# A change to a kernel

A Trainium2 kernel in Tile for eight cores. Each change is traced through the code before it is run; then its result is given, and at the end why.

## The inputs

From the reference program:

~~~python
D_MODEL = 1024
BATCH = 1
SEQ = 1024
DEPTH = 2
CTX_LEN = 256
GRID_W = 64
N_MIXERS = 2
EPS = 1e-6
FN_EXPAND = 2
FN_WIDTH = FN_EXPAND * D_MODEL
FN_GROUPS = 8
FN_GROUP_DIM = FN_WIDTH // FN_GROUPS
DN_HEADS = 8
DN_DK = 128
DN_DV = 256
DN_QK_WIDTH = DN_HEADS * DN_DK
DN_V_WIDTH = DN_HEADS * DN_DV
DN_QKV_WIDTH = 2 * DN_QK_WIDTH + DN_V_WIDTH
DN_PROJ_WIDTH = DN_QKV_WIDTH + DN_V_WIDTH + 4 * DN_HEADS
DN_CONV = 3
DN_CHUNK = 64
N_FOURIER_LAYERS = (DEPTH + 1) // 2
N_DELTA_LAYERS = DEPTH // 2
kernel_name = "hybrid_fourier_gdn_prefix_backbone"
_drawn_inputs = setup_float32
def setup_float32(seed: int = 0) -> dict:
    key = jax.random.key(0)
    ks = jax.random.split(key, 20)
    f32 = jnp.float32
    D = D_MODEL
    nrm = lambda k, shape, s: jax.random.normal(k, shape, f32) * s
    log_dt = jax.random.uniform(ks[15], (N_DELTA_LAYERS, 2, DN_HEADS), f32,
                                math.log(1e-3), math.log(1e-1))
    dt = jnp.exp(log_dt)
    return {
        "x": nrm(ks[0], (BATCH, SEQ, D), 1.0),
        "c": nrm(ks[1], (BATCH, D), 1.0),
        "ctx": nrm(ks[2], (BATCH, CTX_LEN, D), 1.0),
        "c_ctx": nrm(ks[3], (D,), 1.0),
        "mod_w": nrm(ks[4], (DEPTH, D, 3 * D), 0.5 * D ** -0.5),
        "mod_b": nrm(ks[5], (DEPTH, 3 * D), 0.01),
        "norm_g": 1.0 + nrm(ks[6], (DEPTH, D), 0.01),
        "final_g": 1.0 + nrm(ks[7], (D,), 0.01),
        "fn_w_in": nrm(ks[8], (N_FOURIER_LAYERS, D, 2 * FN_WIDTH), D ** -0.5),
        "fn_w_grp": nrm(ks[9], (N_FOURIER_LAYERS, FN_GROUPS, FN_GROUP_DIM, FN_GROUP_DIM), FN_GROUP_DIM ** -0.5),
        "fn_w_out": nrm(ks[10], (N_FOURIER_LAYERS, FN_WIDTH, D), FN_WIDTH ** -0.5),
        "dn_w_in": nrm(ks[11], (N_DELTA_LAYERS, D, DN_PROJ_WIDTH), D ** -0.5),
        "dn_conv": nrm(ks[12], (N_DELTA_LAYERS, DN_CONV, DN_CONV, DN_QKV_WIDTH), 1.0 / DN_CONV),
        "dn_a_log": jnp.log(jax.random.uniform(ks[13], (N_DELTA_LAYERS, 2, DN_HEADS), f32, 1.0, 16.0)),
        "dn_dt_bias": dt + jnp.log(-jnp.expm1(-dt)),
        "dn_norm_g": 1.0 + nrm(ks[14], (N_DELTA_LAYERS, DN_DV), 0.01),
        "dn_w_out": nrm(ks[16], (N_DELTA_LAYERS, DN_V_WIDTH, D), DN_V_WIDTH ** -0.5),
    }
def setup_float32(seed=0):
    import zlib
    import numpy as np
    out = dict(_drawn_inputs(seed))
    spreads = {}
    factors = {'ctx': 29.168,
     'c_ctx': 29.956,
     'mod_b': 5.865,
     'norm_g': 8.0,
     'final_g': 34.193,
     'dn_norm_g': 59.831}
    for name, (base, spread) in spreads.items():
        noise = np.random.default_rng([zlib.crc32(name.encode()), seed]).standard_normal(out[name].shape)
        drawn = base * np.exp(spread * noise) if base else spread * noise
        out[name] = __import__('jax').numpy.asarray(drawn.astype(out[name].dtype))
    for name, factor in factors.items():
        out[name] = (out[name] * factor).astype(out[name].dtype)
    return out
def setup_inputs():
    return {k: jnp.asarray(v).astype(jnp.bfloat16) for k, v in setup_float32(0).items()}
~~~

## The kernel

This version passes the check below. Parts that the changes do not touch are left out, as marked.

~~~python
import itertools
from contextlib import ExitStack
import ml_dtypes
import numpy as np
import concourse.bass as bass
from concourse.replica_groups import PhysicalAddress, get_dma_mask_from_physical, logical_to_physical_core_id
from concourse import mybir
from concourse.kernels.custom_comms.mesh import (
    tile_mesh_allgather_device as allgather,
    tile_mesh_alltoall_device as alltoall,
)
F32 = mybir.dt.float32
BF = mybir.dt.bfloat16
# ... lines 14 to 17 left out
GROUPS = [list(range(8))]
EPS = 1e-6
# ... lines 20 to 28 left out
def constants():
# ... lines 30 to 32 left out
    le = (i[:, None] <= i[None]).astype(np.float64)
    ge = (i[:, None] >= i[None]).astype(np.float64)
    eye = np.eye(128)
    one = np.ones((128, 128))
# ... lines 37 to 48 left out
    ev = 2 * np.pi * ((l * 2 * a) % 1024) / 1024
# ... lines 50 to 57 left out
class Evac:
# ... lines 59 to 69 left out
    def copy(self, out, in_, n, scale=None, eng=None):
        if self.pick(n, eng) == "a":
            if scale is None:
                self.scalar.copy(out, in_)
            else:
                self.scalar.activation(out, in_, AF.Copy, scale=scale)
        elif scale is None:
            self.vector.tensor_copy(out, in_)
        else:
            self.vector.tensor_scalar(out, in_, scale, None, op0=ALU.mult)
# ... lines 80 to 84 left out
class Tables:
    def __init__(self, tc, scalar):
        self.tc, self.scalar, self.cur, self.users = tc, scalar, None, []
    def after(self, ins, name):
        self.tc.add_manual_dep(
            ins, name, mybir.DependencyInfo(mybir.DependencyClass.NoSync, mybir.DependencyReason.DATA), reason="table")
    def load(self, name):
        p = self.scalar.preload_act_table_set(name)
        for u in self.users:
            self.after(p.ins, u)
        self.cur, self.users = p.ins.name, []
# ... lines 96 to 111 left out
def kernel(tc, ins, outs):
    nc = tc.nc
    pid = nc.sync.partition_id()
    P, T, V, S = nc.gpsimd, InOrder(tc, nc.tensor), InOrder(tc, nc.vector), InOrder(tc, nc.scalar)
    ev = Evac(S, V)
    tb = Tables(tc, S)
    load = nc.sync.dma_start
# ... lines 119 to 123 left out
    with ExitStack() as stack:
        cst = stack.enter_context(tc.sbuf_pool(name="cst", bufs=1))
        ps = stack.enter_context(tc.psum_pool(name="ps", bufs=8))
        def bank(dt=F32, tag="b"):
            return ps.tile([128, 512 if dt == F32 else 1024], dt, name=tag, tag=tag, bufs=4)
        cb = cst.tile([128, cb_np.shape[1]], BF, name="cb")
        identf = cst.tile([128, 128], F32, name="identf")[:]
# ... lines 131 to 138 left out
        V.memset(eps_t[:], EPS)
        eps = eps_t[:, 0:1]
        tb.load(LOGEXP)
        def rsqrt(out, in_, tmp, scale):
            tb.act(tmp, in_, AF.Ln, scale=scale, bias=eps)
            tb.act(out, tmp, AF.Exp, scale=-0.5)
# ... lines 145 to 151 left out
        l0 = tc.sbuf_pool(name="l0", bufs=1)
# ... lines 153 to 160 left out
        hT = p0.tile([128, 8, 160], F32, name="hT")
# ... lines 162 to 168 left out
        load(out=cb[:, 0:128], in_=cb_d[:, 0:128])
        load(out=xs[:, 0, :], in_=ins["x"][0, bass.ds(pid * 128, 128), :])
        load(out=xs[0:32, 1, :], in_=ins["ctx"][0, bass.ds(pid * 32, 32), :])
        S.dma_start(out=vrow[0:8, :], in_=ins["c"][0].rearrange("(r p) -> r p", p=128))
        S.dma_start(out=vrow[8:16, :], in_=ins["c_ctx"][:].rearrange("(r p) -> r p", p=128))
        S.dma_start(out=vrow[16:32, :], in_=ins["norm_g"][:, :].rearrange("l (r p) -> (l r) p", p=128))
        S.dma_start(out=vrow[32:38, :], in_=ins["mod_b"][:, :].rearrange("l (r p) -> (l r) p", p=128))
        mw = [p0.tile([128, 8, 384], BF, name="mw")] * 2
        load(out=mw[0][:], in_=ins["mod_w"][0].rearrange("(k p) n -> p k n", p=128))
        w0 = p0.tile([128, 8, 2, 256], BF, name="w0")
        wi = ins["fn_w_in"][0].rearrange("(k p) n -> p k n", p=128)
        load(out=w0[:, :, 0, :], in_=wi[:, :, bass.ds(pid * 256, 256)])
        load(out=w0[:, :, 1, :], in_=wi[:, :, bass.ds(pid * 256 + 2048, 256)])
# ... lines 182 to 184 left out
        def behind(d, first, why):
            for x in d:
                tc.add_manual_dep(x.ins, first.name, mybir.DependencyInfo(
                    mybir.DependencyClass.Sync, mybir.DependencyReason.DATA), reason=why)
        def more_loads(first):
            d = []
            d.append(load(out=dfc[:], in_=dfc_d[:, :, :, :]))
            d.append(load(out=wg[:], in_=ins["fn_w_grp"][0, 0].rearrange("(k p) n -> p k n", p=128)))
            d.append(load(out=cb[:, 128:], in_=cb_d[:, 128:]))
            d.append(load(out=dft[:].rearrange("p l a b c -> p l (a b c)"), in_=dft_d[:, :, :]))
            d.append(load(out=mw[1][:], in_=ins["mod_w"][1].rearrange("(k p) n -> p k n", p=128)))
            wo = ins["fn_w_out"][0].rearrange("(r m p) n -> p r m n", p=128, m=2)
            for mt in range(2):
                for q in range(2):
                    d.append(load(out=wo0[:, 4 * q:4 * q + 4, mt, :], in_=wo[:, 4 * q:4 * q + 4, mt, :]))
            d += [
                load(out=wab[:], in_=wd[:, :, 6144:6176]),
                load(out=al[:, 0:2], in_=ins["dn_a_log"][0, :, 0].partition_broadcast(128)),
                load(out=al[:, 2:4], in_=ins["dn_dt_bias"][0, :, 0].partition_broadcast(128)),
                load(out=crow[0:9, :], in_=cw[:, bass.ds(pid * 128 + 1024, 128)]),
                load(out=w1[:, :, 0:128], in_=wd[:, :, bass.ds(pid * 128 + 1024, 128)]),
                load(out=w1[:, :, 128:256], in_=wd[:, :, bass.ds(pid * 128, 128)]),
                load(out=w1[:, :, 256:512], in_=wd[:, :, bass.ds(pid * 256 + 2048, 256)]),
                load(out=w1[:, :, 512:768], in_=wd[:, :, bass.ds(pid * 256 + 4096, 256)]),
            ]
            for ct, col in enumerate((pid * 128, pid * 256 + 2048, pid * 256 + 2176)):
                for j in range(4):
                    d.append(load(out=crow2[12 * ct + 3 * j:12 * ct + 3 * j + 3, :].rearrange("y (x c) -> y x c", x=3),
                                  in_=ins["dn_conv"][0][:, :, bass.ds(col + 32 * j, 32)]))
            behind(d, first, 'behind the gather')
            P.tensor_copy(identf, ident)
            P.memset(wb[:], 0.0)
            P.tensor_copy(wb[:, 128:160], ident[0:32, 0:32])
        w1 = cst.tile([128, 8, 768], BF, name="w1")
        wab = cst.tile([128, 8, 32], BF, name="wab")
        crow = p0.tile([9, 128], BF, name="crow")
# ... lines 221 to 238 stand in the diff
        nT = [p0.tile([128, 8, 2, 160], BF, name=f"nT{j}") for j in range(4)]
        sct = cst.tile([128, 16], BF, name="sct")
        vT = cst.tile([128, 38], F32, name="vT")
        ms = [cst.tile([128, 6], F32, name=f"ms{l}") for l in range(2)]
        def modulation(l):
            mb = bank()
            for t in range(3):
# ... lines 246 to 248 left out
            V.tensor_tensor(ms[l][:].rearrange("p (t c) -> p t c", c=2), mb[:, 0:6].rearrange("p (t c) -> p t c", c=2),
                            vT[:, 32 + 3 * l:35 + 3 * l].unsqueeze(2).to_broadcast([128, 3, 2]), op=ALU.add)
        def modulation_in(l):
            m = moda[l][:].rearrange("p r (t c) -> p (r t) c", c=2)
            for cnd in range(2):
                V.scalar_tensor_tensor(scl[l][:, cnd, :], m[:, 8:16, cnd], 1.0, vT[:, 16 + 8 * l:24 + 8 * l],
                                       op0=ALU.add, op1=ALU.mult)
# ... lines 256 to 260 left out
        with tc.collective(replica_groups=GROUPS, shared_outs=[t[:] for t in nT] + [moda[0][:]], sems=5) as cc:
            V.memset(ss[:], 1.0)
            S.activation(junk[:, 0, 0:512], xs[:, 0, 0:512], AF.Square, accum_out=ss[:, 0:1])
            V.scalar_tensor_tensor(junk[:, 1, 0:512], xs[:, 0, 512:1024], 1.0, xs[:, 0, 512:1024], op0=ALU.mult, op1=ALU.mult,
                                   accum_out=ss[:, 1:2])
            S.activation(junk[0:32, 0, 512:1024], xs[0:32, 1, 0:512], AF.Square, accum_out=ss[0:32, 2:3])
            V.scalar_tensor_tensor(junk[0:32, 1, 512:1024], xs[0:32, 1, 512:1024], 1.0, xs[0:32, 1, 512:1024], op0=ALU.mult,
                                   op1=ALU.mult, accum_out=ss[0:32, 3:4])
            V.tensor_tensor(ss[:, 4:6], ss[:, 0:4:2], ss[:, 1:4:2], op=ALU.add)
            rsqrt(ss[:, 6:8], ss[:, 4:6], ss[:, 4:6], 1.0 / 1024)
            for h in range(2):
                V.tensor_scalar(xn[:, 0, h * 512:(h + 1) * 512], xs[:, 0, h * 512:(h + 1) * 512], ss[:, 6:7], None, op0=ALU.mult)
                V.tensor_scalar(xn[0:32, 1, h * 512:(h + 1) * 512], xs[0:32, 1, h * 512:(h + 1) * 512], ss[0:32, 7:8], None, op0=ALU.mult)
            n0 = p0.tile([128, 8, 160], BF, name="n0")
            inc = []
            def send_n(j):
                tp = bank(BF)
                for k in range(2):
                    kk = 2 * j + k
                    T.transpose(tp[:, k * 160:k * 160 + 128], xn[:, 0, kk * 128:(kk + 1) * 128], ident)
                    T.transpose(tp[:, k * 160 + 128:k * 160 + 160], xn[0:32, 1, kk * 128:(kk + 1) * 128], ident[0:32, 0:32])
                ev.copy(n0[:, 2 * j:2 * j + 2, :].rearrange("p k t -> p (k t)"), tp[:, 0:320], 320, eng="ad"[j % 2])
                inc.append(cc.remote_dma_broadcast_einops(
                    nT[j][:].rearrange("p r k t -> p r (k t)"), n0[:, 2 * j:2 * j + 2, :].rearrange("p k t -> p (k t)"),
                    remote_sem=cc.sems[j], repeat="R p f -> S p R f"))
# ... lines 286 to 288 left out
            tb.load(SILU)
            tb.act(sct[:], vT[:, 0:16], AF.Silu)
            send_n(0)
            modulation(0)
            incm = cc.remote_dma_broadcast_einops(moda[0][:], ms[0][:], remote_sem=cc.sems[4], repeat="R p f -> S p R f")
            for j in range(1, 4):
                send_n(j)
            trigger = nc.cur_bb.bb.instructions[-1]
            cc.wait_inc(cc.sems[0], inc[0], acquire=[nT[0][:]])
            cc.wait_inc(cc.sems[4], incm, acquire=[moda[0][:]])
            for j in range(1, 4):
                cc.wait_inc(cc.sems[j], inc[j], acquire=[nT[j][:]])
# ... lines 301 to 304 left out
        for uz in range(2):
            for cnd in range(2):
                for k in range(8):
                    if uz and k % 2:
                        S.activation(ws[cnd][:, k, uz, :], w0[:, k, uz, :], AF.Copy, scale=scl[0][:, cnd, k:k + 1])
                    else:
                        V.tensor_scalar(ws[cnd][:, k, uz, :], w0[:, k, uz, :], scl[0][:, cnd, k:k + 1], None, op0=ALU.mult)
        bi = cst.tile([128, 2, 2, 2], F32, name="bi")
        def bias(uz, tag):
# ... lines 314 to 320 left out
            V.tensor_tensor(bi[:, uz, :, :], bi[:, uz, :, :], hl[:, :, 1, :], op=ALU.add)
# ... lines 322 to 335 left out
        for mt in range(2):
            ev.shift(u0[:, mt, :], ub[mt, 0][:], bi[:, 0, mt, 0:1], 512, eng="a")
            for pm_, op in ((0, ALU.add), (1, ALU.subtract)):
                V.scalar_tensor_tensor(uf[:, mt, pm_, :], ub[mt, 1][:], bi[:, 0, mt, 0:1], u0[:, mt, :], op0=ALU.add, op1=op)
# ... lines 340 to 376 left out
        def dft_ctx(mt):
            altb = bank()
            cbk = bank()
            for cs in range(2):
                for lt in range(2):
                    T.matmul(cbk[:, cs * 128:cs * 128 + 128],
                             lhsT=Ac[:, lt, cs * 256 + mt * 128:cs * 256 + (mt + 1) * 128],
                             rhs=dft[:, lt, cs, 0, 0:256:2], start=lt == 0, stop=lt == 1)
# ... lines 385 to 388 left out
            S.copy(qc[:, mt, :], cbk[:, 128:256])
            V.tensor_tensor(f[:, mt, 1024:1152], cbk[:, 0:128], qc[:, mt, :], op=ALU.subtract)
            V.tensor_tensor(f[:, mt, 1279:1152:-1], cbk[:, 1:128], qc[:, mt, 1:128], op=ALU.add)
            V.tensor_copy(f[:, mt, 1152:1153], altb[:, 1:2])
            V.tensor_copy(f[:, mt, 512:513], altb[:, 0:1])
            V.tensor_tensor(fz[mt][:, :, 128:160], f[:, mt, 1024:1280].rearrange("p (s t) -> p s t", s=8),
                            sz[:, mt, 1024:1280].rearrange("p (s t) -> p s t", s=8), op=ALU.mult)
        def dft_lat(mt):
            qb, pb = bank(), bank()
            for (dst, cs) in ((qb, 1), (pb, 0)):
                for par in range(2):
                    for lt in range(4):
                        T.matmul(dst[:, par * 256:(par + 1) * 256],
                                 lhsT=A[:, lt, par, cs * 256 + mt * 128:cs * 256 + (mt + 1) * 128],
                                 rhs=dft[:, lt, cs, par, :], start=lt == 0, stop=lt == 3)
            S.copy(qs[:, mt, :], qb[:])
# ... lines 405 to 407 left out
            V.tensor_tensor(f[:, mt, 1022:512:-2], pb[:, 1:256], qs[:, mt, 1:256], op=ALU.add)
            V.tensor_tensor(f[:, mt, 1023:512:-2], pb[:, 256:512], qs[:, mt, 256:512], op=ALU.add)
            for a in (0, 4):
                V.tensor_tensor(fz[mt][:, a:a + 4, 0:128], f[:, mt, 128 * a:128 * a + 512].rearrange("p (s t) -> p s t", t=128),
                                sz[:, mt, 128 * a:128 * a + 512].rearrange("p (s t) -> p s t", t=128), op=ALU.mult)
        modulation(1)
        allgather(tc, moda[1][:], ms[1][:], "R p f -> S p R f", replica_groups=GROUPS)
        with tc.collective(replica_groups=GROUPS, shared_outs=[fa[0][:], fa[1][:]], sems=2) as cc:
            incs = []
            for mt in range(2):
                dft_ctx(mt)
                dft_lat(mt)
                incs.append(cc.remote_dma_broadcast_einops(fa[mt][:], fz[mt][:], remote_sem=cc.sems[mt],
                                                           rearrange="R P S F -> S P R F"))
                if mt == 0:
# ... lines 423 to 425 left out
                    tb.load(LOGEXP)
# ... lines 427 to 434 left out
                    for i in range(9):
                        V.tensor_scalar(dg[:, i, :], ident, taps[:, i:i + 1], None, op0=ALU.mult)
                    V.tensor_tensor(sw[:], eye32[0:96, :].unsqueeze(1).to_broadcast([96, 36, 32]),
                                    taps[0:96, 16:52].unsqueeze(2).to_broadcast([96, 36, 32]), op=ALU.mult)
                    for k in range(8):
# ... lines 440 to 442 left out
                        ev.copy(xT[:, k, :], tp[:, 0:160], 160, eng="a")
            for mt in range(2):
                cc.wait_inc(cc.sems[mt], incs[mt], acquire=[fa[mt][:]])
        m1 = modulation_in(1)
        shb1 = split_shift(m1, "shb1")
        hs = xT
        ob = [bank(tag="b" if k < 4 else "f") for k in range(8)]
        for mt in range(2):
            for k in ((4, 5, 6, 7, 0, 1, 2, 3), range(8))[mt]:
# ... lines 452 to 454 left out
                if mt:
                    for cnd, a, e in ((0, 0, 128), (1, 128, 160)):
                        V.scalar_tensor_tensor(hT[:, k, a:e], ob[k][:, a:e], m0[:, 16 + k, cnd:cnd + 1], xT[:, k, a:e],
                                               op0=ALU.mult, op1=ALU.add)
                    S.activation(sq[:, k, :], hT[:, k, :], AF.Square)
                    S.activation(hs[:, k, 0:128], hT[:, k, 0:128], AF.Copy, scale=scl[1][:, 0, k:k + 1])
                    V.tensor_scalar(hs[:, k, 128:160], hT[:, k, 128:160], scl[1][:, 1, k:k + 1], None, op0=ALU.mult)
        ssb = bank()
        T.strict = True
# ... lines 464 to 472 left out
        rsqrt(rsb[:], ssb[:, 0:160], lnb[:], 1.0 / 1024)
        rs_ins = nc.cur_bb.bb.instructions[-1].name
# ... lines 475 to 478 left out
                         start=k == 0, stop=k == 7)
        for j in range(4):
            held = V.tensor_tensor(nsend[:, 2 * j:2 * j + 2, :], hs[:, 2 * j:2 * j + 2, :],
                                   rsb[:].unsqueeze(1).to_broadcast([128, 2, 160]), op=ALU.mult).ins.name
        last_n = held
        hl = b[:, 0:24].rearrange("p (m h c) -> p m h c", m=6, h=2)
# ... lines 485 to 494 stand in the diff
        b = bank()
        for (r, c, t) in ((128, 0, 0), (32, 32, 128)):
            for k in range(8):
                T.matmul(b[0:r, c:c + 32], lhsT=nsend[:, k, t:t + r], rhs=wab[:, k, :], start=k == 0, stop=False)
            T.matmul(b[0:r, c:c + 32], lhsT=sel2[:, c // 32, 0:r], rhs=bab[:], start=False, stop=True)
        V.tensor_copy(abs_[:, :, 0:4], b[:, 0:32].rearrange("p (x h) -> p h x", h=8))
        held = V.tensor_copy(abs_[0:32, :, 4:8], b[0:32, 32:64].rearrange("p (x h) -> p h x", h=8)).ins.name
        bz = cst.tile([1, 256], BF, name="bz")
        T.strict = False
        l0.__exit__(None, None, None)
        p1 = stack.enter_context(tc.sbuf_pool(name="l1", bufs=1, reuse_waits="tile"))
        lm = tc.sbuf_pool(name="lm", bufs=1, reuse_waits="tile")
        pm = lm.__enter__()
# ... lines 508 to 514 stand in the diff
                    remote_sem=cc.sems[j], repeat="R p f -> S p R f")
            incs = [gather(0), gather(1)]
# ... lines 517 to 527 stand in the diff
        V.tensor_copy(ea[:, 2:4], al[:, 2:4])
        tb.act(ea[:, 0:2], al[:, 0:2], AF.Exp)
        pad = pc.tile([128, 2, 1446], BF, name="pad")
        stk = pc.tile([96, 4, 1444], BF, name="stk")
        plat = [pad[:, a, 0:1188].rearrange("p (r c) -> p r c", c=66) for a in range(2)]
        for a in range(2):
            for r in (0, 17):
# ... lines 535 to 543 left out
        for i_ in (P.memset(xb[:], 0.0),
                   P.tensor_copy(Tn[:].rearrange("p a b c -> p (a b) c"), ident.unsqueeze(1).to_broadcast([128, 20, 128])),
                   P.tensor_copy(Tt[:].rearrange("p a b c -> p (a b) c"), ident.unsqueeze(1).to_broadcast([128, 20, 128]))):
            tb.after(i_.ins, trigger.name)
        def rhs_tok(k, blk):
            if blk < 2:
                return nA[k // 2][:, 4 * blk:4 * blk + 4, k % 2, 0:128]
            return nA[k // 2][:, :, k % 2, 128:160]
# ... lines 552 to 554 left out
        def project_out(b, ct, blk, eng):
            if blk < 2:
                ev.shift(plat[ct % 2][:, 1 + 8 * blk:9 + 8 * blk, 1:65], b[:].rearrange("p (r c) -> p r c", c=64),
                         bk[:, ct, 0:1], 512, eng=eng)
            else:
                ev.shift(pad[:, ct % 2, 1189:1445], b[:, 0:256], bk[:, ct, 1:2], 256, eng=eng)
        def stack3(ct):
            n = 1186 if ct == 1 else 1444
            for dx in range(3):
                for j in range(4):
                    load(out=stk[32 * dx:32 * dx + 32, j, 0:n], in_=pad[32 * j:32 * j + 32, ct % 2, dx:dx + n])
        def conv(ct):
            bs = {blk: bank(tag="f") for blk in ((0, 1) if ct == 1 else (2, 0, 1))}
            for blk, b in bs.items():
                if ct == 0:
                    for tap in range(9) if blk < 2 else range(3, 6):
                        dy, dx = tap // 3, tap % 3
                        rhs = plat[0][:, 8 * blk + dy:8 * blk + dy + 8, dx:dx + 64] if blk < 2 else pad[:, 0, 1188 + dx:1444 + dx]
                        T.matmul(b[:, 0:512 if blk < 2 else 256], lhsT=dg[:, tap, :], rhs=rhs, start=tap == (0 if blk < 2 else 3),
                                 stop=tap == (8 if blk < 2 else 5))
                else:
                    for dy in range(3) if blk < 2 else (1,):
                        for j in range(4):
                            if blk < 2:
                                rhs = stk[:, j, (8 * blk + dy) * 66:(8 * blk + dy + 8) * 66].rearrange("p (r c) -> p r c", c=66)[:, :, 0:64]
                            else:
                                rhs = stk[:, j, 1188:1444]
                            T.matmul(b[32 * j:32 * j + 32, 0:512 if blk < 2 else 256], lhsT=sw[:, 12 * (ct - 1) + 3 * j + dy, :],
                                     rhs=rhs, start=dy == (0 if blk < 2 else 1), stop=dy == (2 if blk < 2 else 1),
                                     tile_position=(0, 32 * j))
            yield 1800 if ct == 1 else 2150
            for blk, b in bs.items():
                n, o = (512, 256 + 512 * blk) if blk < 2 else (256, 0)
                tb.act(kq[:, ct, o:o + n], b[:, 0:n], AF.Silu)
                yield 600
        def run(g):
            for _ in g:
                pass
        def weave(main, fill, ratio):
            owed = 0.0
            for cost in main:
                owed += cost * ratio
                while owed > 0:
                    c = next(fill, None)
# ... lines 599 to 609 left out
        T.strict = True
# ... lines 611 to 615 left out
        V.tensor_copy(ac[:, 0, :, :], abr[0:32, :, 4:8])
        V.tensor_tensor(ac[:, 1, :, :], abr[0:32, :, 4:8], ac[:, 0, :, :], op=ALU.subtract)
# ... lines 618 to 624 left out
        V.tensor_copy(ab[:, 2:10, :], abr[:, :, 0:4])
# ... lines 626 to 645 left out
        def decay(gs, tag="f"):
            for (n0, n, d) in gs:
# ... lines 648 to 656 left out
                cs = cg[:, d, chunk[d][n0]:chunk[d][n0] + n] if chunk[d][n0 + 1] > chunk[d][n0] else None
                for a, m in ([(0, n)] if cs is not None else [(0, 2), (2, 2)] if n0 == 0 else [(0, n)]):
                    c0 = chunk[d][n0 + a]
# ... lines 660 to 695 left out
        ssk = cst.tile([128, 20], F32, name="ssk")
# ... lines 697 to 706 left out
        for c0, c1 in ((0, 2), (2, 6), (6, 10)):
# ... lines 708 to 714 left out
        T.strict = False
# ... lines 716 to 738 left out
        def key_grams():
# ... lines 740 to 742 left out
            at = {}
# ... lines 744 to 770 left out
        def query_norms():
            for c in (2, 6):
                squares(1, c, c + 4)
                yield 200
            norms(1, 2, "f")
            yield 200
# ... lines 777 to 787 left out
        def key_norms():
            I32 = mybir.dt.int32
            V.tensor_scalar(tn_[:].bitcast(I32), ssk[:, 0:10].bitcast(I32), 1, None, op0=ALU.arith_shift_right)
            V.tensor_scalar(y0[:].bitcast(I32), tn_[:].bitcast(I32), -1, 0x5F3759DF, op0=ALU.mult, op1=ALU.add)
            yield 0
            for _ in range(3):
                V.tensor_tensor(tn_[:], y0[:], y0[:], op=ALU.mult)
                yield 0
                V.tensor_tensor(tn_[:], tn_[:], ssk[:, 0:10], op=ALU.mult)
                yield 0
                V.tensor_scalar(tn_[:], tn_[:], -0.5, 1.5, op0=ALU.mult, op1=ALU.add)
                yield 0
                V.tensor_tensor(y0[:], y0[:], tn_[:], op=ALU.mult)
                yield 0
            V.scalar_tensor_tensor(nk[:], y0[:], -1.0, ssk[:, 0:10], op0=ALU.mult, op1=ALU.mult)
# ... lines 803 to 806 left out
        def mask(up, lv, n):
            return mk[:, up, lv, :].rearrange("p (b s) -> p b s", s=1 << lv).unsqueeze(1).to_broadcast([128, n, 64 >> lv, 1 << lv])
        def half(b, o, n, lv):
            return b[:, o:o + n * 64].rearrange("p (c b s) -> p c b s", c=n, s=1 << lv)
        def solve_level(g, lv):
# ... lines 812 to 818 left out
            if lv == 0:
                V.copy_predicated(sel(tn, 0, d), mask(d, 0, n), half(b, 0, n, 0))
                V.copy_predicated(sel(tt, 0, 1 - d), mask(1 - d, 0, n), sel(apk[:, d, n0:n0 + n, 0, :], 0, 1 - d))
                return
            S.copy(sel(x, lv, d), half(b, 0, n, lv))
# ... lines 824 to 827 left out
            if lv < 6:
# ... lines 829 to 831 left out
                V.copy_predicated(sel(tn, lv, d), mask(d, lv, n), half(y, 0, n, lv))
                V.copy_predicated(sel(tt, lv, 1 - d), mask(1 - d, lv, n), half(y, 256, n, lv))
            else:
                r, q = (64, 0) if d == 0 else (0, 64)
                ev.copy(tn[r:r + 64, :, q:q + 64], y[r:r + 64, 0:n * 64].rearrange("p (c i) -> p c i", c=n), n * 64)
            yield n * 70
        def solve(slots):
            for slot in slots:
                act = []
                for g in range(6):
                    lv = slot - 2 * (g // 2)
                    if 0 <= lv < 7:
                        act.append(solve_level(g, lv))
                while act:
                    live = []
                    for a in act:
                        if slot == 1:
                            advance(4)
                        c = next(a, None)
                        if c is not None:
                            live.append(a)
# ... lines 853 to 855 left out
        def tokens(ct):
            for c0, c1 in parts[ct:]:
                b = bank(BF, "f")
                for c in range(c0, c1):
                    T.transpose(b[:, (c - c0) * 128:(c - c0 + 1) * 128], kq[:, ct, c * 128:(c + 1) * 128], ident)
                dst = tok[:, c0:c1, :] if ct == 0 else qtok[:, c0 - 2:c1 - 2, :]
                S.copy(dst.rearrange("p a b -> p (a b)"), b[:, 0:128 * (c1 - c0)])
                yield 264
        def scaled_keys():
            for n_ in range(10):
                for d in range(2):
                    c = chunk[d][n_]
                    P.tensor_scalar(apk[:, d, n_, 2, :], tok[:, c, :], kcs[:, d, c:c + 1], None, op0=ALU.mult)
                    P.tensor_scalar(ek[:, d, n_, :], tok[:, c, :], ex[:, d, 0, c:c + 1], None, op0=ALU.mult)
        def value_tokens():
            for c0, c1 in parts:
                b = bank(BF, "f")
                for c in range(c0, c1):
                    for j in range(2):
                        o = (c - c0) * 256 + j * 128
                        T.transpose(b[:, o:o + 128], kq[:, 2 + j, c * 128:(c + 1) * 128], ident)
                    if c % 2:
                        yield 264
                for c in range(c0, c1):
                    ev.copy(vn[:, c, :], b[:, (c - c0) * 256:(c - c0 + 1) * 256], 256, scale=nk[:, c:c + 1], eng="ad"[c % 2])
                    yield 200
        def gating(rs):
            for r in rs:
                b = bank(tag="f")
                for k in range(8):
                    T.matmul(b[:, 0:256], lhsT=nA[k // 2][:, r, k % 2, 0:128], rhs=w1[:, k, 512:768], start=k == 0, stop=False)
                    if k == 3:
                        yield 525
                T.matmul(b[:, 0:256], lhsT=ones[0:1, :], rhs=bz[0:1, :], start=False, stop=True)
# ... lines 890 to 903 stand in the diff
            scaled_keys()
# ... lines 905 to 911 stand in the diff
                    yield cost
                    next(small, None)
                    if i >= skip and n:
                        yield next(v)
                        next(small, None)
                        n -= 1
                for _ in range(n):
                    yield next(v)
                    next(small, None)
            yield from beside(conv(1), 1, v1, 4)
            stack3(2)
            yield from beside(query_grams(), 0, v1, 2)
            for _ in small:
                pass
            small = query_decay()
            yield from beside(tokens(1), 0, z, 2)
# ... lines 928 to 944 stand in the diff
        wo1 = [pb.tile([128, 11, 1024], BF, name="wo1a"), p1.tile([128, 5, 1024], BF, name="wo1b")]
        wl = [load(out=wo1[1][:], in_=ins["dn_w_out"][0, 11 * 128:, :].rearrange("(k p) n -> p k n", p=128)),
              load(out=wo1[0][:], in_=ins["dn_w_out"][0, 0:11 * 128, :].rearrange("(k p) n -> p k n", p=128))]
        behind(wl, last[0], "behind the exchanges")
        hg = p1.tile([128, 2, 10, 256], BF, name="hg")
        nm = p1.tile([128, 2, 10, 256], BF, name="nm")
        st = p1.tile([128, 2, 10, 256], BF, name="st")
        sso = cst.tile([128, 8], F32, name="sso")
# ... lines 953 to 961 stand in the diff
            for d in range(2):
                T.matmul(b[:, 256 * d + o:256 * d + 256], lhsT=Tn[:, d, n_, :],
                         rhs=apk[:, d, n_, 1 + o // 128:3, :].rearrange("p a b -> p (a b)"), start=True, stop=True)
            ev.copy(hg[:, :, n_, o:256], b[:].rearrange("p (d x) -> p d x", d=2)[:, :, o:256], 512 - 2 * o)
        def op_nm(n_):
            o = 0 if n_ >= 2 else 128
            b = bank(tag="f")
# ... lines 969 to 974 left out
            ev.copy(nm[:, :, n_, o:256], b[:].rearrange("p (d x) -> p d x", d=2)[:, :, o:256], 512 - 2 * o)
        def op_state(n_, d):
# ... lines 977 to 981 left out
            ev.copy(st[:, d, n_, :], b[:, 0:256], 256, eng="a" if d else "d")
        ys = {}
        last_yt = [None]
        def op_out(r):
# ... lines 986 to 993 left out
            S.activation(oj[:], b[:, 0:256], AF.Square, accum_out=sso[:, r:r + 1])
            tb.act(so[:, r:r + 1], sso[:, r:r + 1], AF.Ln, scale=1.0 / 256, bias=bo[:, r:r + 1])
            tb.act(fo[:, r:r + 1], so[:, r:r + 1], AF.Exp, scale=-0.5)
            ys[r] = pm.tile([128, 256], BF, name="y", tag="y", bufs=4)
            V.scalar_tensor_tensor(ys[r][:], b[:, 0:256], fo[:, r:r + 1], zg[:, r, :], op0=ALU.mult, op1=ALU.mult)
        def op_yt(r):
# ... lines 1000 to 1006 stand in the diff
                if i < 10:
                    op_hg(i)
                    yield 262
                if 1 <= i < 11:
                    op_nm(i - 1)
                    yield 520
                if 2 <= i < 11:
                    for d in range(2):
                        op_state(i - 2, d)
                        yield 218
                for r in outs_at.get(i - 2, ()):
                    op_out(r)
                    yield 436
                for r in outs_at.get(i - 3, ()):
                    op_yt(r)
                    yield 112
        def mixed(a, b):
            a, b, owed = iter(a), iter(b), 0.0
            for cost in a:
                yield cost
                owed += cost
                while owed > 0:
                    c = next(b, None)
                    if c is None:
                        break
# ... lines 1032 to 1088 stand in the diff
~~~

## The check

Each version is built for the chip and then run in the instruction-level simulator with its race detector on. The run must end, and the outputs must be finite and agree with the reference within bounds. A version can fail by a data race, a semaphore race, a deadlock, NaN or inf, wrong values, a read of memory that it has not written, or a refusal by the build. The simulator fills memory that was never written with NaN and refuses most reads of bytes that still belong to an earlier tile. Tile gives a tile its slot at its first write; tiles of one tag take their slots in the order in which the code first writes them, while other ready work may be reordered; a deadlock over slots is found when the kernel is built. The race detector takes semaphore waits and drains, with what follows from them, as order. Queue order serves between TensorE's matmuls and transposes, except in the row-tile case below; on another engine it does not order a compute instruction's write after an earlier compute instruction's read, whatever the distance. It also counts as data races, when nothing orders them, two engines on one PSUM bank and 32-partition quadrant, reads included; two matmuls from different row tiles of one tiling mode into one bank and quadrant; and two Pool instructions in which different Q7 cores both read or both write the same 16 partitions, the cores being counted from each operand's start partition. A wait on an engine's compute instruction covers its earlier compute instructions. Most reads of SBUF or PSUM bytes last written under another tensor's name are refused, padding included.

## Change 1, to the kernel above

~~~diff
--- before.py
+++ after.py
@@ -221,18 +221,20 @@
         crow2 = p0.tile([36, 96], BF, name="crow2")
         al = cst.tile([128, 4], BF, name="al")
         ng = cst.tile([128, 256], BF, name="ng")
-        fg = cst.tile([128, 1024], BF, name="fg")
+        fg = cst.tile([128, 512], BF, name="fg")
+        fold = cst.tile([128, 128], F32, name="fold")
         wd = ins["dn_w_in"][0].rearrange("(k p) n -> p k n", p=128)
         cw = ins["dn_conv"][0].rearrange("a b n -> (a b) n")
         def late_loads(first):
             d = [
                 load(out=mk[:], in_=mk_d[:, :, :, :]),
                 load(out=ng[:], in_=ins["dn_norm_g"][0].partition_broadcast(128)),
-                load(out=fg[:], in_=ins["final_g"][:].partition_broadcast(128)),
+                load(out=fg[0:64, :], in_=ins["final_g"][0:512].partition_broadcast(64)),
+                load(out=fg[64:128, :], in_=ins["final_g"][512:1024].partition_broadcast(64)),
             ]
             behind(d, first, 'behind the exchange')
-        htok = cst.tile([128, 1024], F32, name="htok")
-        gtr = cst.tile([128, 1024], F32, name="gtr")
+        hx = cst.tile([128, 8, 8, 16], F32, name="hx")
+        hr = cst.tile([128, 8, 8, 16], F32, name="hr")
         moda = [cst.tile([128, 8, 6], F32, name=f"moda{l}") for l in range(2)]
         scl = [cst.tile([128, 2, 8], F32, name=f"scl{l}") for l in range(2)]
         nsend = cst.tile([128, 8, 160], BF, name="nsend")
@@ -485,10 +487,8 @@
         tb.after(V.tensor_copy(bk[:], hl[:, :, 0, :]).ins, last_n)
         V.tensor_tensor(bk[:], bk[:], hl[:, :, 1, :], op=ALU.add)
         for h in range(2):
-            b = bank(tag="f")
-            for k in range(4):
-                T.transpose(b[:, k * 128:(k + 1) * 128], hT[:, 4 * h + k, 0:128], identf)
-            tb.after(S.copy(htok[:, h * 512:(h + 1) * 512], b[:]).ins, rs_ins)
+            tb.after(S.copy(hx[:, :, 4 * h:4 * h + 4, :].rearrange("p s k t -> p k s t"),
+                            hT[:, 4 * h:4 * h + 4, 0:128].rearrange("p k (s t) -> p k s t", s=8)).ins, rs_ins)
         abs_ = cst.tile([128, 8, 8], F32, name="abs_")
         abr = cst.tile([128, 8, 8], F32, name="abr")
         V.memset(abs_[:], 0.0)
@@ -508,7 +508,7 @@
         pa = stack.enter_context(tc.sbuf_pool(name="la", bufs=1, side="right", reuse_waits="tile"))
         lc = tc.sbuf_pool(name="lc", bufs=1, side="right", reuse_waits="tile")
         nA = [pa.tile([128, 8, 2, 160], BF, name=f"nA{j}") for j in range(4)]
-        with tc.collective(replica_groups=GROUPS, shared_outs=[t[:] for t in nA] + [abr[:]], sems=5) as cc:
+        with tc.collective(replica_groups=GROUPS, shared_outs=[t[:] for t in nA] + [abr[:], hr[:]], sems=6) as cc:
             def gather(j):
                 return cc.remote_dma_broadcast_einops(
                     nA[j][:].rearrange("p r k t -> p r (k t)"), nsend[:, 2 * j:2 * j + 2, :].rearrange("p k t -> p (k t)"),
@@ -517,11 +517,14 @@
             inca = cc.remote_dma_broadcast_einops(abr[:], abs_[:], remote_sem=cc.sems[4], rearrange="R P S F -> S P R F")
             incs += [gather(j) for j in range(2, 4)]
             trigger = nc.cur_bb.bb.instructions[-1]
+            inch = cc.remote_dma_broadcast_einops(hr[:].rearrange("p s k t -> p s (k t)"), hx[:].rearrange("p s k t -> p s (k t)"),
+                                                  remote_sem=cc.sems[5], rearrange="R P S F -> S P R F")
             for j in range(2):
                 cc.wait_inc(cc.sems[j], incs[j], acquire=[nA[j][:]])
             cc.wait_inc(cc.sems[4], inca, acquire=[abr[:]])
             for j in range(2, 4):
                 cc.wait_inc(cc.sems[j], incs[j], acquire=[nA[j][:]])
+            cc.wait_inc(cc.sems[5], inch, acquire=[hr[:]])
         late_loads(trigger)
         pc = lc.__enter__()
         ea = cst.tile([128, 4], F32, name="ea")
@@ -890,14 +893,6 @@
                 tb.act(zg[:, r, :], b[:, 0:256], AF.Silu)
                 V.tensor_tensor(zg[:, r, :], zg[:, r, :], ng[:], op=ALU.mult)
                 yield 600
-        def gate_row():
-            for h in range(2):
-                b = bank(tag="f")
-                for k in range(4):
-                    T.matmul(b[:, k * 128:(k + 1) * 128], lhsT=m1[:, 16 + 4 * h + k, 0:1].to_broadcast([128, 128]), rhs=identf,
-                             start=True, stop=True)
-                    yield 260
-                S.copy(gtr[:, h * 512:(h + 1) * 512], b[:])
         last = [None]
         def early():
             yield from tokens(0)
@@ -905,7 +900,7 @@
             advance(99)
             v1 = itertools.chain(*(v_job(3, blk, "f", "a") for blk in (2, 0, 1)))
             yield from v_job(2, 1, "f", "a")
-            z = gating((3, 4, 2, 5))
+            z = gating((3, 4, 2, 5, 1, 6))
             small = key_norms()
             def beside(g, skip, v, n):
                 for i, cost in enumerate(g):
@@ -928,17 +923,16 @@
             yield from beside(conv(2), 1, z, 2)
             stack3(3)
             last[0] = nc.cur_bb.bb.instructions[-1]
-            yield from beside(gate_row(), 0, z, 4)
-            yield from conv(3)
-            yield from beside(value_tokens(), 0, z, 0)
+            for _ in range(4):
+                yield next(z)
+                next(small, None)
+            yield from beside(conv(3), 1, z, 2)
+            yield from beside(value_tokens(), 1, z, 2)
             for _ in small:
                 pass
-            yield from query_norms()
         fill = early()
         weave(solve(range(2)), fill, 5.0)
         weave(solve(range(2, 9)), fill, 2.4)
-        left = list(fill)
-        print("left", sum(left))
         run(fill)
         lc.__exit__(None, None, None)
         pb = stack.enter_context(tc.sbuf_pool(name="lb", bufs=1, side="right", reuse_waits="tile"))
@@ -953,9 +947,10 @@
         so = cst.tile([128, 8], F32, name="so")
         fo = cst.tile([128, 8], F32, name="fo")
         bo = cst.tile([128, 8], F32, name="bo")
-        V.tensor_scalar(bo[:], ssk[:, 12:20], 128 * EPS, None, op0=ALU.mult)
         oj = cst.tile([128, 256], BF, name="oj")
-        yT = p1.tile([128, 8, 2, 128], BF, name="yT")
+        halves = [(2, 3, 4, 5), (0, 1, 6, 7)]
+        yT = [p1.tile([128, 8, 2, 4, 16], BF, name=f"yT{e}") for e in range(2)]
+        ya = [p1.tile([128, 8, 2, 64], BF, name="ya0")]
         def op_hg(n_):
             o = 0 if n_ >= 2 else 128
             b = bank(tag="f")
@@ -1000,7 +995,11 @@
             yb = bank(BF, "f")
             for j in range(2):
                 last_yt[0] = T.transpose(yb[:, j * 128:(j + 1) * 128], ys[r][:, j * 128:(j + 1) * 128], ident).ins.name
-            ev.copy(yT[:, r, :, :].rearrange("p a b -> p (a b)"), yb[:, 0:256], 256)
+            e = 0 if r in halves[0] else 1
+            ev.copy(yT[e][:, :, :, halves[e].index(r), :], yb[:, 0:256].rearrange("p (j s t) -> p s j t", j=2, s=8), 256)
+        def exchange(e):
+            alltoall(tc, ya[e][:].rearrange("p s j t -> p s (j t)"), yT[e][:].rearrange("p s j r t -> p s (j r t)"),
+                     replica_groups=GROUPS)
         outs_at = {6: (3, 4), 7: (2, 5), 8: (1, 6), 9: (0, 7)}
         def operators(steps):
             for i in steps:
@@ -1032,57 +1031,95 @@
                     yield c
                     owed -= c
             yield from b
-        fill = gating((1, 6, 0, 7))
+        def rest():
+            yield from query_norms()
+            V.tensor_scalar(bo[:], ssk[:, 12:20], 128 * EPS, None, op0=ALU.mult)
+            yield from gating((0, 7))
+        P.tensor_tensor(fold[:].rearrange("p (a b) -> p a b", a=2), identf[:, 0:64].unsqueeze(1).to_broadcast([128, 2, 64]),
+                        identf[:, 64:128].unsqueeze(1).to_broadcast([128, 2, 64]), op=ALU.add)
+        hx_ = hx[:].rearrange("p a b t -> p (a b t)").rearrange("p (k q t) -> p k q t", k=8, t=16)
+        for q, r, n in ((0, 2, 4), (4, 0, 2), (6, 6, 2)):
+            P.tensor_copy(hx_[:, :, q:q + n, :], hr[:, r:r + n, :, :].rearrange("p r k t -> p k r t"))
+        fill = rest()
         weave(mixed(solve(range(9, 11)), operators(range(8))), fill, 0.6)
         run(fill)
         tb.load(LOGEXP)
-        run(operators(range(8, 16)))
+        run(operators(range(8, 11)))
+        exchange(0)
+        run(operators(range(11, 12)))
+        gt = nA[0][:].rearrange("p a b c -> p (a b c)")[:, 0:1024].bitcast(F32)
+        res = hr[:].rearrange("p a b c -> p (a b c)").rearrange("p (e n) -> p e n", e=2)
+        def spread(b, lhsT):
+            for k in range(4):
+                for fh in range(2):
+                    T.matmul(b[64 * fh:64 * fh + 64, k * 128:(k + 1) * 128], lhsT=lhsT(4 * fh + k), rhs=identf,
+                             start=True, stop=True, tile_position=(0, 64 * fh))
+        b = bank(tag="f")
+        spread(b, lambda k: m1[:, 16 + k, 0:1].to_broadcast([128, 64]))
+        S.copy(gt, b[:])
+        hk = hx[:].rearrange("p a b t -> p (a b t)").rearrange("p (k e m) -> p k e m", k=8, e=2)
+        for e in range(2):
+            b = bank(tag="f")
+            spread(b, lambda k: hk[:, k, e, :])
+            S.copy(res[:, e, :], b[:])
+        run(operators(range(12, 16)))
+        lm.__exit__(None, None, None)
+        pe = stack.enter_context(tc.sbuf_pool(name="le", bufs=1, reuse_waits="tile"))
+        ya.append(pe.tile([128, 8, 2, 64], BF, name="ya1"))
+        exchange(1)
+        h2 = pe.tile([128, 2, 512], F32, name="h2")
+        hf = pe.tile([128, 2, 512], F32, name="hf")
+        jf = pe.tile([128, 2, 512], BF, name="jf")
+        ssf = cst.tile([128, 8], F32, name="ssf")
+        fin = [pe.tile([128, 512], BF, name=f"fin{e}") for e in range(2)]
+        every = pe.tile([128, 8, 2, 512], BF, name="every")
+        tb.after(P.memset(every[:], 0.0).ins, nc.cur_bb.bb.instructions[-1].name)
+        def out_proj(e, c0, c1):
+            b = bank()
+            for kk in range(16):
+                for fh in range(2):
+                    T.matmul(b[64 * fh:64 * fh + 64, 0:c1 - c0], lhsT=ya[e][:, kk // 2, kk % 2, :],
+                             rhs=wo1[kk // 11][:, kk % 11, 512 * fh + c0:512 * fh + c1], start=kk == 0, stop=kk == 15,
+                             tile_position=(0, 64 * fh))
+            return b
+        def residual(e, b, c0, c1, at):
+            V.tensor_tensor(h2[:, e, c0:c1], b[:, 0:c1 - c0], gt[:, c0:c1], op=ALU.mult)
+            V.tensor_tensor(h2[:, e, c0:c1], h2[:, e, c0:c1], res[:, e, c0:c1], op=ALU.add)
+            S.activation(jf[:, e, c0:c1], h2[:, e, c0:c1], AF.Square, accum_out=ssf[:, at:at + 1])
+            V.tensor_tensor(hf[:, e, c0:c1], h2[:, e, c0:c1], fg[:, c0:c1], op=ALU.mult)
+        def final_norm(e, at):
+            b = bank()
+            for i, a in enumerate(at):
+                T.matmul(b[:, 0:1], lhsT=fold[:], rhs=ssf[:, a:a + 1], start=i == 0, stop=i == len(at) - 1)
+            rsqrt(ssf[:, 6 + e:7 + e], b[:, 0:1], ssf[:, 4 + e:5 + e], 1.0 / 1024)
+            V.tensor_scalar(fin[e][:, 0:256], hf[:, e, 0:256], ssf[:, 6 + e:7 + e], None, op0=ALU.mult)
+            S.activation(fin[e][:, 256:512], hf[:, e, 256:512], AF.Copy, scale=ssf[:, 6 + e:7 + e])
+        b0 = out_proj(0, 0, 512)
+        residual(0, b0, 0, 512, 0)
+        b1 = out_proj(1, 0, 256)
+        final_norm(0, (0,))
+        b2 = out_proj(1, 256, 512)
+        residual(1, b1, 0, 256, 1)
+        residual(1, b2, 256, 512, 2)
+        final_norm(1, (1, 2))
         for e in (T, V, S):
             e.strict = False
-        lm.__exit__(None, None, None)
-        pe = stack.enter_context(tc.sbuf_pool(name="le", bufs=1, reuse_waits="tile"))
-        ya = pe.tile([128, 8, 256], BF, name="ya")
-        alltoall(tc, ya[:], yT[:].rearrange("p s m t -> p s (m t)"), replica_groups=GROUPS)
-        h2 = pe.tile([128, 1024], F32, name="h2")
-        hf = pe.tile([128, 1024], F32, name="hf")
-        jf = pe.tile([128, 1024], BF, name="jf")
-        ssf = cst.tile([128, 8], F32, name="ssf")
-        for h in range(4):
-            cs = slice(h * 256, (h + 1) * 256)
-            b = bank()
-            for kk in range(16):
-                T.matmul(b[:, 0:256], lhsT=ya[:, kk // 2, (kk % 2) * 128:(kk % 2 + 1) * 128], rhs=wo1[kk // 11][:, kk % 11, cs],
-                         start=kk == 0, stop=kk == 15)
-            V.tensor_tensor(h2[:, cs], b[:, 0:256], gtr[:, cs], op=ALU.mult)
-            V.tensor_tensor(h2[:, cs], h2[:, cs], htok[:, cs], op=ALU.add)
-            S.activation(jf[:, cs], h2[:, cs], AF.Square, accum_out=ssf[:, h:h + 1])
-            V.tensor_tensor(hf[:, cs], h2[:, cs], fg[:, cs], op=ALU.mult)
-        V.tensor_reduce(ssf[:, 4:5], ssf[:, 0:4], axis=mybir.AxisListType.X, op=ALU.add)
-        rsqrt(ssf[:, 6:7], ssf[:, 4:5], ssf[:, 5:6], 1.0 / 1024)
-        fin = pe.tile([128, 1024], BF, name="fin")
-        every = pe.tile([128, 8, 1024], BF, name="every")
-        P.memset(every[:], 0.0)
-        with tc.collective(replica_groups=GROUPS, shared_outs=[every[:]], sems=4) as cc:
-            for h in range(4):
-                cs = slice(h * 256, (h + 1) * 256)
-                if h % 2:
-                    S.activation(fin[:, cs], hf[:, cs], AF.Copy, scale=ssf[:, 6:7])
-                else:
-                    V.tensor_scalar(fin[:, cs], hf[:, cs], ssf[:, 6:7], None, op0=ALU.mult)
+        with tc.collective(replica_groups=GROUPS, shared_outs=[every[:]], sems=2) as cc:
             for arm in tc.SwitchCoreId([mybir.EngineType.Pool], n=128):
                 first = arm.logical - arm.logical % 8
                 phys = [logical_to_physical_core_id(first + r) for r in range(8)]
                 to = PhysicalAddress.from_phys(phys[0])
                 mask = [get_dma_mask_from_physical(p, phys[0]) for p in phys]
                 me = arm.logical % 8
-                for h in range(4):
-                    cs = slice(h * 256, (h + 1) * 256)
-                    cc.remote_dma(every[:, me, cs], fin[:, cs], remote_sem=cc.sems[h], pid=to.pnc, routing_id=to.rid,
+                for e in range(2):
+                    cc.remote_dma(every[:, me, e, :], fin[e][:], remote_sem=cc.sems[e], pid=to.pnc, routing_id=to.rid,
                                   dma_engine_mask=mask[me])
                 if me == 0:
-                    for h in range(4):
-                        cs = slice(h * 256, (h + 1) * 256)
-                        cc.wait_inc(cc.sems[h], sum(m.bit_count() for m in mask), acquire=[every[:, :, cs]])
-        for h in range(4):
-            cs = slice(h * 256, (h + 1) * 256)
-            nc.sync.dma_start(out=outs[0][0][:, cs].rearrange("(r p) n -> p r n", p=128), in_=every[:, :, cs])
+                    for e in range(2):
+                        cc.wait_inc(cc.sems[e], sum(m.bit_count() for m in mask), acquire=[every[:, :, e, :]])
+        rows = outs[0][0].rearrange("(r s t) n -> r t s n", r=8, s=8)
+        for e in range(2):
+            for fh in range(2):
+                for i, r in enumerate(halves[e]):
+                    p = 64 * fh + 16 * i
+                    (nc.sync if fh else nc.scalar).dma_start(out=rows[r, :, :, 512 * fh:512 * fh + 512], in_=every[p:p + 16, :, e, :])
~~~

### Trace

1. The hunks, in the diff's order.
 - `fg` shrinks to [128, 512], loaded as two 64-partition halves. `fold` (512 B) is new. `htok`/`gtr` become `hx`/`hr`, 4 KiB each.
 - The bank-"f" transposes become `S.copy` into `hx`.
 - The second gather gets a sixth semaphore and sends `hx` to `hr`.
 - `gate_row` goes. `z` covers six blocks, `query_norms` leaves `early()`, and the `left` print goes.
 - `bo`'s write moves. `yT` and `ya` split in two.
 - `op_yt` writes `yT[e]`, and `exchange(e)` is new.
 - The tail has `rest()`, `fold`, a Pool reorder of `hr` into `hx`, `gt` over `nA[0]`, `res` over `hr`, two exchanges, column-tiled `out_proj`, `final_norm`, a dependency on the memset of `every`, two final semaphores and new output DMAs.

2. `fg` halves. `fg[0:64, :]` takes features 0 to 511 and `fg[64:128, :]` takes 512 to 1023. The reader is `hf[:, e, c0:c1]` with partition 64·fh + token. All 128 partitions are written before use, and the halves match `fh`.

3. `hx` and its exchange. The copy sets hx[p, s, k, t] = hT[p, k, 16s+t] for k in 4h..4h+3, so both trips fill it. The input and output views have three free dims, and `hT` is read before `l0.__exit__`. The send uses `"R P S F -> S P R F"`, so core S gets hr[p, R, k, t], which is token 16S+t of block R. Both views are [128, 8, 128]. `sems=6` gives indices 0 to 5: 0–3 for the gathers, 4 for `abr`, 5 for `hr`. Index 5 has one sender call and one `wait_inc(cc.sems[5], inch, acquire=[hr[:]])`. No other wait names it.

4. Does `next(z)` run dry, which inside a generator would be an error? `gating` yields 525 at k == 3 and 600 at the end, two per block, so six blocks give 12. Takers: `beside(tokens(1), 0, z, 2)` 2, `conv(2)` 2, the loop of four 4, `conv(3)` 2, `value_tokens` 2. The sum is 12. The last one returned is block 6's `yield 600`, after its `zg` multiply, so blocks 3, 4, 2, 5, 1, 6 are complete. Blocks 0 and 7 are in `rest()`.

5. Is `bo` written before `op_out` reads it? `outs_at` starts at 6 and is looked up with i-2, so the first `op_out` is at i = 8. `operators(range(8))` ends at 7, and `run(fill)` drains `rest()` before `range(8, 11)`. `bo` is in time. `query_norms` now runs after `lc.__exit__`; whether `squares` touches a tile of `pc` depends on left-out lines, and no finding is made there.

6. Is `yT[0]` complete at `exchange(0)`? With i-3, i = 9 does `op_yt` of (3, 4) and i = 10 of (2, 5). `range(8, 11)` includes both, so halves[0] = (2, 3, 4, 5) is full. i = 11 does (1, 6) and i = 12 does (0, 7), both before `exchange(1)`. The copy's views are [128, 8, 2, 16] on both sides, and the exchange's views are [128, 8, 128].

7. Reorder. `hx_` is indexed (k, q, t). The triples (0,2,4), (4,0,2), (6,6,2) place blocks 2 3 4 5 | 0 1 | 6 7, which is `halves` in order. The copy overwrites `hx`, which the remote DMA read, through the same tile, so Tile's access history holds that order. The Pool operands start at partition 0 and each core keeps its own 16 partitions. `identf` and `fold` likewise stay within a core, and none of these is in PSUM.

8. `gt` takes 1024 BF elements of `nA[0]` as 512 F32, from a 2560-element row. The last reader of `nA[0]` is `gating((0, 7))`, drained earlier, and the access is tracked on the same tile. `res` overwrites `hr` after Pool's reads, also on the same tile, and holds 2·512 = 1024 F32, which fits exactly.

9. PSUM in `spread` and `out_proj`. `tile_position=(0, 64 * fh)` matches output partitions 64·fh. These are column tiles sharing row tile 0, so no two row tiles meet in a bank. Would `start` for fh = 1 clear fh = 0's sum? The Trainium skill's PSUM page says the zero region is the bank times the quadrants written. Quadrants 0–1 and 2–3 are disjoint, so the interleaved groups stand. In `out_proj` kk = 0 uses head 0, j 0; kk = 10 is the last in `wo1[0]`; kk = 11 is `wo1[1][:, 0]`; kk = 15 is head 7, j 1 at index 4 of 5.

10. Norm. `fold[p, m]` is 1 where p and m agree modulo 64, so the matmul adds the two feature halves of one token. `ssf` columns: sums 0, 1, 2; temporaries 4, 5; results 6, 7. Each is written before it is read. Four "b" banks cover b0, b1, the norm bank and b2. In T's strict order the first norm matmul waits on S's square of b0, which needs nothing later on T.

11. Output. Partition 64·fh+16i+t of `every[:, s, e]` goes to row 128r+16s+t, columns 512·fh onward, with shape [16, 8, 512] on both sides. The final collective's two semaphores match its two sends and waits. Growth in space is about 2 KiB in `p1` less 0.5 KiB in `cst`, and the total cannot be formed.

12. The memset's edge: `tb.after(P.memset(every[:], 0.0).ins, nc.cur_bb.bb.instructions[-1].name)`. Which instruction does the second argument name? Python evaluates arguments left to right, so `P.memset` is traced first, and the lookup of the last instruction comes after it. The list grows at trace time: `rs_ins = nc.cur_bb.bb.instructions[-1].name` directly follows `rsqrt` and is used as its last instruction's name, and `trigger` is taken likewise after a send. So [-1] is the memset itself.

13. What does that edge mean? `after(ins, name)` calls `add_manual_dep(ins, name, ...)`, and `load` uses it to put the new table load behind its earlier users, so `ins` is held until `name` is issued. Here both are the memset. The other uses, such as `last_n`, `rs_ins` and `trigger.name`, name an instruction recorded beforehand, so none of them is a self-edge. `NoSync` removes only the semaphore; the edge still constrains the schedule. An instruction that must follow itself never becomes ready. `every` is then never first written, and the final collective and output DMAs that use it cannot be scheduled. No printed line excludes a self-edge.

14. Ranking. Layout, semaphore counts, PSUM quadrants and generator counts all close. The self-edge does not depend on any schedule or data, and it is met when the kernel is scheduled, before any simulation. The forecast is a cycle of one instruction, found as a deadlock at build. The remaining doubt is whether an edge from an instruction to itself is dropped silently, in which case the rest of the change reads as correct.

Verdict before the run: it deadlocks (chance of passing: 27 in 100).

### Result

The version passed the check.

## Why change 1 passed

A near version was refused by the build:

~~~text
AssertionError: matmul: the stationary operand (lhsT) lowers to [[1024, 128], [128, 4], [1, 16]], which must be a [K, M] pattern with exactly one free dimension (got 3 dims including the partition dim); slice or rearrange lhsT so its free dims merge (the compiler back end: "RHS AP can only have one free dimension")
~~~

From that version to this one:

~~~diff
--- before.py
+++ after.py
@@ -1036,4 +1036,9 @@
             V.tensor_scalar(bo[:], ssk[:, 12:20], 128 * EPS, None, op0=ALU.mult)
             yield from gating((0, 7))
+        P.tensor_tensor(fold[:].rearrange("p (a b) -> p a b", a=2), identf[:, 0:64].unsqueeze(1).to_broadcast([128, 2, 64]),
+                        identf[:, 64:128].unsqueeze(1).to_broadcast([128, 2, 64]), op=ALU.add)
+        hx_ = hx[:].rearrange("p a b t -> p (a b t)").rearrange("p (k q t) -> p k q t", k=8, t=16)
+        for q, r, n in ((0, 2, 4), (4, 0, 2), (6, 6, 2)):
+            P.tensor_copy(hx_[:, :, q:q + n, :], hr[:, r:r + n, :, :].rearrange("p r k t -> p k r t"))
         fill = rest()
         weave(mixed(solve(range(9, 11)), operators(range(8))), fill, 0.6)
@@ -1044,7 +1049,5 @@
         run(operators(range(11, 12)))
         gt = nA[0][:].rearrange("p a b c -> p (a b c)")[:, 0:1024].bitcast(F32)
-        res = hx[:].rearrange("p a b c -> p (a b c)").rearrange("p (e n) -> p e n", e=2)
-        P.tensor_tensor(fold[:].rearrange("p (a b) -> p a b", a=2), identf[:, 0:64].unsqueeze(1).to_broadcast([128, 2, 64]),
-                        identf[:, 64:128].unsqueeze(1).to_broadcast([128, 2, 64]), op=ALU.add)
+        res = hr[:].rearrange("p a b c -> p (a b c)").rearrange("p (e n) -> p e n", e=2)
         def spread(b, lhsT):
             for k in range(4):
@@ -1055,8 +1058,8 @@
         spread(b, lambda k: m1[:, 16 + k, 0:1].to_broadcast([128, 64]))
         S.copy(gt, b[:])
-        hv = hr[:].rearrange("p (a b) k t -> p a b k t", b=2)
-        for e, hs_ in enumerate((hv[:, 1:3], hv[:, 0:4:3])):
+        hk = hx[:].rearrange("p a b t -> p (a b t)").rearrange("p (k e m) -> p k e m", k=8, e=2)
+        for e in range(2):
             b = bank(tag="f")
-            spread(b, lambda k: hs_[:, :, :, k, :])
+            spread(b, lambda k: hk[:, k, e, :])
             S.copy(res[:, e, :], b[:])
         run(operators(range(12, 16)))
~~~

The riskiest new operand is the residual's stationary operand in `spread`, `lhsT=lhsT(4 * fh + k)`. The near version passed `hs_[:, :, :, k, :]`, a strided pick of blocks from `hr` whose free dims cannot merge. The build refused it: the pattern `[[1024, 128], [128, 4], [1, 16]]` has two free dimensions, and the message states the rule that `lhsT` must have exactly one.

This version first has Pool pack the blocks: `P.tensor_copy(hx_[:, :, q:q + n, :], hr[:, r:r + n, :, :].rearrange("p r k t -> p k r t"))`. In the view `p (k e m)`, `hk[:, k, e, :]` is then 64 adjacent elements, one free dimension. The triples (0,2,4), (4,0,2), (6,6,2) give the order 2 3 4 5 | 0 1 6 7, which is `halves`.

The roles of the buffers had to swap. `hx` now holds operands, so `res` lies over `hr`, which the copies have finished reading; Tile tracks both on the same tiles. The two residual `spread` passes take `hk` from `hx`, and the copies after them write `res` in `hr`, so the second pass reads nothing that the first copy overwrote.

The other `lhsT` in `spread`, `m1[:, 16 + k, 0:1].to_broadcast([128, 64])`, has one free dimension too.

On a chip. No chip run of this version is shown, and a pass in the simulator leaves that open.

The trace in hindsight. The argument of steps 12 to 14 went wrong. Step 12 inferred, from Python's argument order and two similar lookups, that the memset of `every` is the last entry of `nc.cur_bb.bb.instructions` when the lookup runs, and step 13 assumed, with no printed support, that an edge from an instruction to itself makes it unready for ever. The run refutes the conclusion, not each premise: either the name is another instruction's, or such an edge is harmless. The printed lines do not settle which. They did show that the conclusion rested on builder behaviour printed nowhere, and step 14's own doubt, that the edge might be dropped, should have outweighed a finding.

Step 7 checked the order, shapes and Pool cores of the reorder but never asked why it exists. Step 9 took the matmuls of `spread` without counting the free dimensions of `hk[:, k, e, :]`, the place where the near version was refused. Printed code answers it: `k=8, e=2` leaves m = 64 adjacent elements. Step 4's count of 12 and step 6's op order hold on recount.

To carry over. When a change feeds a matmul without `perf_mode=DoubleRow` a stationary operand from a rearranged buffer, count its free dimensions after merging adjacent strides: the builder takes exactly one. Do not rest a deadlock on a dependency edge whose handling no line, message or page states.
